# A change to a kernel

A Trainium2 kernel in Tile for eight cores. Each change is traced through the code before it is run; then its result is given, and at the end why.

## The inputs

From the reference program:

~~~python
D_MODEL = 2048
BATCH = 1
SEQ = 256
DEPTH = 2
HEAD_DIM = 64
ATTN_WIDTH = D_MODEL // 2
N_Q_HEADS = ATTN_WIDTH // HEAD_DIM
N_KV_HEADS = N_Q_HEADS // 4
Q_PER_KV = N_Q_HEADS // N_KV_HEADS
KV_WIDTH = N_KV_HEADS * HEAD_DIM
WINDOW = 128
ATTN_BLOCK = 128
SSM_WIDTH = D_MODEL - ATTN_WIDTH
SSM_HEAD_DIM = 64
SSM_HEADS = SSM_WIDTH // SSM_HEAD_DIM
SSM_GROUPS = 4
HEADS_PER_GROUP = SSM_HEADS // SSM_GROUPS
D_STATE = 128
CONV_WIDTH = 4
CHUNK = 128
CONV_CH = SSM_WIDTH + 2 * SSM_GROUPS * D_STATE
MIX_WIDTH = ATTN_WIDTH + SSM_WIDTH
SPLIT_SIZES = (ATTN_WIDTH, KV_WIDTH, KV_WIDTH, SSM_WIDTH, CONV_CH, SSM_HEADS)
IN_PROJ_WIDTH = sum(SPLIT_SIZES)
SPLIT_POINTS = tuple(int(s) for s in np.cumsum(SPLIT_SIZES)[:-1])
D_FF = ((8 * D_MODEL // 3 + 255) // 256) * 256
EPS = 1e-6
DT_MIN = 0.001
DT_MAX = 0.1
kernel_name = 'hybrid_swa_sink_mamba2_parallel_heads'
_drawn_inputs = setup_float32
def setup_float32(seed: int = 0) -> dict:
    key = jax.random.key(0)
    ks = jax.random.split(key, 20)
    f32 = jnp.float32
    def nrm(k, shape, scale):
        return jax.random.normal(k, shape, f32) * scale
    log_dt = jax.random.uniform(ks[9], (DEPTH, SSM_HEADS), f32,
                                float(np.log(DT_MIN)), float(np.log(DT_MAX)))
    dt0 = jnp.exp(log_dt)
    dt_bias = dt0 + jnp.log(-jnp.expm1(-dt0))
    return {
        'x': nrm(ks[0], (BATCH, SEQ, D_MODEL), 1.0),
        'attn_norm_w': 1.0 + nrm(ks[1], (DEPTH, D_MODEL), 0.02),
        'w_in': nrm(ks[2], (DEPTH, D_MODEL, IN_PROJ_WIDTH), D_MODEL ** -0.5),
        'q_norm_w': 1.0 + nrm(ks[3], (DEPTH, HEAD_DIM), 0.02),
        'k_norm_w': 1.0 + nrm(ks[4], (DEPTH, HEAD_DIM), 0.02),
        'sinks': nrm(ks[5], (DEPTH, N_Q_HEADS), 0.5),
        'conv_w': nrm(ks[6], (DEPTH, CONV_WIDTH, CONV_CH), CONV_WIDTH ** -0.5),
        'conv_b': nrm(ks[7], (DEPTH, CONV_CH), 0.02),
        'dt_bias': dt_bias,
        'a_log': jnp.log(jax.random.uniform(ks[8], (DEPTH, SSM_HEADS), f32, 1.0, 16.0)),
        'd_skip': 1.0 + nrm(ks[10], (DEPTH, SSM_HEADS), 0.1),
        'ssm_norm_w': 1.0 + nrm(ks[11], (DEPTH, SSM_WIDTH), 0.02),
        'w_out': nrm(ks[12], (DEPTH, MIX_WIDTH, D_MODEL), MIX_WIDTH ** -0.5),
        'ffn_norm_w': 1.0 + nrm(ks[13], (DEPTH, D_MODEL), 0.02),
        'w_gate': nrm(ks[14], (DEPTH, D_MODEL, D_FF), D_MODEL ** -0.5),
        'w_up': nrm(ks[15], (DEPTH, D_MODEL, D_FF), D_MODEL ** -0.5),
        'w_down': nrm(ks[16], (DEPTH, D_FF, D_MODEL), D_FF ** -0.5),
    }
def setup_float32(seed=0):
    import zlib
    import numpy as np
    out = dict(_drawn_inputs(seed))
    spreads = {}
    factors = {'q_norm_w': 8.0,
     'k_norm_w': 8.0,
     'sinks': 87.978,
     'ssm_norm_w': 3.326,
     'ffn_norm_w': 3.181}
    for name, (base, spread) in spreads.items():
        noise = np.random.default_rng([zlib.crc32(name.encode()), seed]).standard_normal(out[name].shape)
        drawn = base * np.exp(spread * noise) if base else spread * noise
        out[name] = __import__('jax').numpy.asarray(drawn.astype(out[name].dtype))
    for name, factor in factors.items():
        out[name] = (out[name] * factor).astype(out[name].dtype)
    return out
def setup_inputs():
    return {k: jnp.asarray(v).astype(jnp.bfloat16) for k, v in setup_float32(0).items()}
~~~

## The kernel

This version passes the check below.

~~~python
import numpy as np
from concourse import mybir
import concourse.bass as bass
BF = mybir.dt.bfloat16
F16 = mybir.dt.float16
F32 = mybir.dt.float32
ACT = mybir.ActivationFunctionType
ALU = mybir.AluOpType
AX = mybir.AxisListType
MESH = ("core_a", "core_b", "hbm")
P = 128
EPS = 1e-6
NIN = 578
HALF = 289
def input_shard_spec():
    return {
        "w_in": (None, None, MESH),
        "w_out": (None, None, MESH),
        "w_gate": (None, None, MESH),
        "w_up": (None, None, MESH),
        "w_down": (None, None, MESH),
        "ffn_norm_w": (None, MESH),
        "ssm_norm_w": (None, MESH),
        "sinks": (None, MESH),
        "dt_bias": (None, MESH),
        "a_log": (None, MESH),
        "d_skip": (None, MESH),
    }
def bc(ap, dim, n):
    shape = list(ap.shape)
    shape[dim] = n
    return ap.broadcast_to(shape)
def _const_tables():
    r = np.arange(P)[:, None]
    j = np.arange(2 * P)[None, :]
    dist = P + r - j
    valid = (dist >= 0) & (dist < P)
    distv = np.where(valid, dist, 0).astype(np.float32)
    neg = np.where(valid, 0.0, -1e30).astype(np.float32)
    tri = (np.arange(P)[:, None] <= np.arange(P)[None, :]).astype(np.float32)
    ident = np.eye(P, dtype=np.float32)
    import ml_dtypes
    big = np.concatenate([distv, neg, tri, ident], axis=1).astype(ml_dtypes.bfloat16)
    percore = np.zeros((8, 12), np.float32)
    for c in range(8):
        for i in range(2):
            percore[c, i] = -(2.0 ** (-8.0 * (2 * c + i + 1) / 16))
        percore[c, 2 + 2 * (c // 2): 4 + 2 * (c // 2)] = 1.0
    return big, percore.reshape(1, 96)
def kernel(tc, ins, outs):
    nc = tc.nc
    G = [list(range(8))]
    big_np, percore_np = _const_tables()
    big_d = nc.inline_tensor(big_np, name="const_big")
    pc_d = nc.inline_tensor(percore_np, name="const_percore")
    from contextlib import ExitStack
    es = ExitStack()
    with es:
        cp = es.enter_context(tc.sbuf_pool(name="const", bufs=1))
        wp = es.enter_context(tc.sbuf_pool(name="weights", bufs=1))
        gp = es.enter_context(tc.sbuf_pool(name="gath", bufs=1))
        sp = es.enter_context(tc.sbuf_pool(name="work", bufs=1))
        st_es = ExitStack()
        st = st_es.enter_context(tc.sbuf_pool(name="start", bufs=1))
        ps_big = es.enter_context(tc.psum_pool(name="psbig", bufs=4))
        ps_acc = es.enter_context(tc.psum_pool(name="psacc", bufs=1))
        ps_sm = es.enter_context(tc.psum_pool(name="pssm", bufs=3))
        V, S, T, GP = nc.vector, nc.scalar, nc.tensor, nc.gpsimd
        wide = [gp.tile([P, 2, 8 * 3 * P], BF, name=f"wide{b}") for b in range(2)]
        projg = [wide[b][:].rearrange("p a c -> p (a c)").bitcast(F16)[:, 0:8 * NIN].rearrange("p (r c) -> p r c", r=8)
                 for b in range(2)]
        projg = [projg, projg]
        ssg = [[gp.tile([P, 8, 1], F32, name=f"ssg{l}{b}") for b in range(2)] for l in range(2)]
        mixa = [[gp.tile([P, 8, P], BF, name=f"mixa{b}") for b in range(2)]] * 2
        mixs = [[gp.tile([P, 8, P], BF, name=f"mixs{b}") for b in range(2)]] * 2
        xg = [[gp.tile([P, 8, 2, P], BF, name=f"xg{i}{b}") for b in range(2)] for i in range(2)]
        xg = [xg[0], xg[1], xg[0]]
        xsg = [[gp.tile([P, 8, 1], F32, name=f"xsg{i}{b}") for b in range(2)] for i in range(3)]
        hg = [[[wide[b][:, g, :].rearrange("p (r c f) -> p r c f", r=8, c=3) for g in range(2)] for b in range(2)]] * 2
        og = [xg[1][b][:].rearrange("p r c f -> p r (c f)") for b in range(2)]
        shared = []
        for b in range(2):
            shared += [wide[b][:], xg[0][b][:], xg[1][b][:], mixa[0][b][:], mixs[0][b][:]]
            for l in range(2):
                shared += [ssg[l][b][:]]
            for i in range(3):
                shared += [xsg[i][b][:]]
        cc = es.enter_context(tc.collective(replica_groups=G, shared_outs=shared, sems=46))
        semi = iter(cc.sems)
        def ag(dst, src, pat="R p f -> S p R f"):
            sem = next(semi)
            inc = cc.remote_dma_broadcast_einops(dst, src, remote_sem=sem, repeat=pat)
            cc.wait_inc(sem, inc, acquire=[dst])
        xtok = [xg[1][b][:].rearrange("p r c f -> p (r c f)") for b in range(2)]
        table = st.tile([P, 768], BF, name="table")
        rowa = st.tile([32, P], BF, name="rowa")
        S.dma_start(out=rowa[:], in_=ins["attn_norm_w"].rearrange("l (k p) -> (l k) p", p=P))
        nc.sync.dma_start(out=xtok[0], in_=ins["x"][0, 0:P, :])
        S.dma_start(out=table[:], in_=big_d[:, :])
        nc.sync.dma_start(out=xtok[1], in_=ins["x"][0, P:2 * P, :])
        distv, negm, trib, identb0 = table[:, 0:256], table[:, 256:512], table[:, 512:640], table[:, 640:768]
        pid_v = V.partition_id()
        pid_act = S.partition_id()
        pid_pe = T.partition_id()
        wq = []
        def wload(out, in_):
            d = nc.sync.dma_start(out=out, in_=in_)
            if len(wq) >= 11:
                tc.add_manual_dep(d.ins, wq[-3].ins.name,
                                  mybir.DependencyInfo(mybir.DependencyClass.Sync, mybir.DependencyReason.DATA),
                                  reason="bounded weight queue")
            wq.append(d)
        def load_win(l):
            t = [wp.tile([P, 2, NIN], BF, name=f"win{k}", tag=f"win{k}") for k in range(8)]
            v = ins["w_in"][l].rearrange("(k p) c -> p k c", p=P)
            for k in range(8):
                wload(out=t[k][:], in_=v[:, 2 * k:2 * k + 2, :])
            return t
        def load_wout(l):
            t = [wp.tile([P, 4, 256], BF, name=f"wo{k}", tag=f"wo{k}") for k in range(4)]
            v = ins["w_out"][l].rearrange("(k p) c -> p k c", p=P)
            for k in range(4):
                wload(out=t[k][:], in_=v[:, 4 * k:4 * k + 4, :])
            return t
        def load_wgu(l):
            t = [wp.tile([P, 2, 2, 704], BF, name=f"wgu{k}", tag=f"wgu{k}") for k in range(8)]
            vg = ins["w_gate"][l].rearrange("(k p) c -> p k c", p=P)
            vu = ins["w_up"][l].rearrange("(k p) c -> p k c", p=P)
            for k in range(8):
                wload(out=t[k][:, :, 0, :], in_=vg[:, 2 * k:2 * k + 2, :])
                wload(out=t[k][:, :, 1, :], in_=vu[:, 2 * k:2 * k + 2, :])
            return t
        wdt = cp.tile([P, 8, 256], BF, name="wdt")
        GP.memset(wdt[64:128], 0.0)
        def load_wdn(l):
            t = [wp.tile([P, 5, 256], BF, name=f"wd{r}", tag=f"wd{r}") for r in range(8)]
            v = ins["w_down"][l].rearrange("(r q) c -> r q c", q=704)
            for r in range(8):
                wload(out=t[r][:], in_=v[r, 0:640, :].rearrange("(i p) c -> p i c", p=P))
            wload(out=wdt[0:64, :, :], in_=v[:, 640:704, :].rearrange("r p c -> p r c"))
            return t
        W = {}
        W["in", 0] = load_win(0)
        roww = st.tile([P, P], BF, name="roww")
        nc.sync.dma_start(out=roww[:], in_=ins["conv_w"].rearrange("l j (k p) -> (l j k) p", p=P))
        pid_gp = nc.sync.partition_id()
        cbo = cp.tile([1, 2, 3, P], BF, name="cbo")
        nc.sync.dma_start(out=cbo[0:1, :, 0, :], in_=ins["conv_b"][:, bass.ds(pid_gp * P, P)].unsqueeze(0))
        for i, off in ((1, 1024), (2, 1536)):
            nc.sync.dma_start(out=cbo[0:1, :, i, :], in_=ins["conv_b"][:, bass.ds((pid_gp // 2) * P + off, P)].unsqueeze(0))
        rowc = st.tile([10, P], BF, name="rowc")
        nc.sync.dma_start(out=rowc[0:2, :], in_=ins["ssm_norm_w"][:, :])
        nc.sync.dma_start(out=rowc[2:6, :], in_=ins["ffn_norm_w"].rearrange("l (k p) -> (l k) p", p=P))
        for i, n in enumerate(["q_norm_w", "k_norm_w"]):
            nc.sync.dma_start(out=rowc[6 + 2 * i:8 + 2 * i, :].rearrange("l (d c) -> l d c", d=2), in_=bc(ins[n][:, :].unsqueeze(1), 1, 2))
        hb = cp.tile([P, 4, 4], BF, name="hb")
        for i, n in enumerate(["sinks", "dt_bias", "a_log", "d_skip"]):
            nc.sync.dma_start(out=hb[:, i, :], in_=bc(ins[n].rearrange("l h -> (l h)").unsqueeze(0), 0, P))
        pcall = st.tile([P, 96], F32, name="pcall")
        nc.sync.dma_start(out=pcall[:], in_=bc(pc_d[:, :], 0, P))
        W["out", 0] = load_wout(0)
        W["gu", 0] = load_wgu(0)
        W["dn", 0] = load_wdn(0)
        identb = cp.tile([P, P], BF, name="identb")
        V.tensor_copy(identb[:], identb0)
        identh = cp.tile([P, P], F16, name="identh")
        V.tensor_copy(identh[:], identb0)
        onesf = cp.tile([P, 1], F32, name="onesf")
        GP.memset(onesf[:], 1.0)
        onesb = cp.tile([P, P], BF, name="onesb")
        GP.memset(onesb[:], 1.0)
        mhalf = cp.tile([P, 4], F32, name="mhalf")
        GP.memset(mhalf[:], -0.5)
        def rsqrt(out, ss, n, cnt):
            t_ = sp.tile([P, 4], F32, name="rsq", tag="rsq", bufs=4)
            V.tensor_scalar(t_[:, 0:n], ss, cnt * EPS, None, ALU.add)
            GP.tensor_tensor(out, t_[:, 0:n], mhalf[:, 0:n], ALU.pow)
        cola = cp.tile([P, 32], F32, name="cola")
        colp = ps_sm.tile([P, 32], BF, name="sm", tag="sm")
        T.transpose(colp[:], rowa[:], identb[0:32, 0:32])
        V.tensor_copy(cola[:], colp[:])
        hT = [xg[0][b][:].rearrange("p r c f -> p (r c) f").bitcast(F16) for b in range(2)]
        xres = cp.tile([P, 2, 256], F32, name="xres")
        xn0 = st.tile([P, 2048], F16, name="xn0")
        xn = [[xn0[:, 0:1024], xn0[:, 1024:2048]],
              [mixa[0][b][:].rearrange("p r f -> p (r f)").bitcast(F16) for b in range(2)]]
        for b in range(2):
            ss0 = sp.tile([P, 2], F32, name="ss0", bufs=2)
            S.activation(xn[b][0], xtok[b][:, 0:1024], ACT.Square, accum_out=ss0[:, 0:1])
            V.scalar_tensor_tensor(xn[b][1], xtok[b][:, 1024:2048], 1.0, xtok[b][:, 1024:2048],
                                   ALU.mult, ALU.mult, accum_out=ss0[:, 1:2])
            sst = sp.tile([P, 1], F32, name="sst", bufs=2)
            V.scalar_tensor_tensor(sst[:], ss0[:, 0:1], 2048 * EPS, ss0[:, 1:2], ALU.add, ALU.add)
            r = sp.tile([P, 1], F32, name="rs0", bufs=2)
            GP.tensor_tensor(r[:], sst[:], mhalf[:, 0:1], ALU.pow)
            for hh in range(2):
                V.tensor_scalar(xn[b][hh], xtok[b][:, hh * 1024:(hh + 1) * 1024], r[:], 2048 ** 0.5, ALU.mult, ALU.mult)
            for q in range(4):
                tp = ps_sm.tile([P, 4, P], F16, name="sm", tag="sm")
                for i in range(4):
                    k = 4 * q + i
                    T.transpose(tp[:, i, :], xn[b][k // 8][:, (k % 8) * P:(k % 8 + 1) * P], identh[:])
                V.tensor_tensor(hT[b][:, 4 * q:4 * q + 4, :], tp[:],
                                bc(cola[:, 4 * q:4 * q + 4].unsqueeze(2), 2, P), ALU.mult)
        def residual():
            for b in range(2):
                tp = ps_sm.tile([P, 2, P], BF, name="sm", tag="sm")
                for i in range(2):
                    T.transpose(tp[:, i, :], xtok[b][:, bass.ds(pid_pe * 256 + i * P, P)], identb[:])
                S.copy(xres[:, :, b * P:(b + 1) * P], tp[:])
        def in_mm(l, bs, lhs):
            w = W["in", l]
            acc = {}
            for b in bs:
                for h in range(2):
                    acc[b, h] = ps_big.tile([P, HALF], F32, name="big", tag="big")
            for k in range(16):
                for b in bs:
                    for h in range(2):
                        T.matmul(acc[b, h][:], lhs(b, k), w[k // 2][:, k % 2, h * HALF:(h + 1) * HALF],
                                 start=k == 0, stop=k == 15)
            return acc
        def in_send(l, b, acc, rs):
            msg = sp.tile([P, NIN], F16, name="pmsg", tag="pmsg", bufs=2)
            for h in range(2):
                if rs is None:
                    S.activation(msg[:, h * HALF:(h + 1) * HALF], acc[b, h][:], ACT.Copy)
                else:
                    S.activation(msg[:, h * HALF:(h + 1) * HALF], acc[b, h][:], ACT.Copy, scale=rs)
            ag(projg[l][b], msg[:])
        tri = cp.tile([P, P], F32, name="tri")
        trs = cp.tile([P, P], F32, name="trs")
        tri8 = cp.tile([P, P], BF, name="tri8")
        hbf = cp.tile([P, 4, 4], F32, name="hbf")
        dtb = lambda l: hbf[:, 1, 2 * l:2 * l + 2]
        nega = cp.tile([P, 4], F32, name="nega")
        bias = cp.tile([P, 2, 256], F32, name="bias")
        pcb = cp.tile([P, 12], F32, name="pcb")
        pmask = pcb[:, 2:10]
        diag = [cp.tile([P, 3, 4, P], BF, name=f"diag{l}") for l in range(2)]
        dfull = [cp.tile([P, 2, 64], F32, name=f"dfull{l}") for l in range(2)]
        qkw = cp.tile([P, 2], F32, name="qkw")
        colw = cp.tile([P, P], F32, name="colw")
        colt = cp.tile([P, 3, 8], F32, name="colt")
        colc = cp.tile([P, 10], F32, name="colc")
        colown = cp.tile([P, 2], F32, name="colown")
        ssmw = cp.tile([P, 2], F32, name="ssmw")
        tb = [cp.tile([P, 2, 257], F32, name=f"t{b}") for b in range(2)]
        def consts():
            V.tensor_copy(tri[:], trib)
            V.tensor_scalar(trs[:], trib, -1.0, 1.0, ALU.mult, ALU.add)
            V.tensor_scalar(tri8[:], trib, 0.125, None, ALU.mult)
            V.tensor_copy(hbf[:], hb[:])
            S.activation(nega[:], hb[:, 2, :], ACT.Exp)
            V.tensor_scalar(nega[:], nega[:], -1.0, None, ALU.mult)
            V.tensor_copy(pcb[:], pcall[:, bass.ds(pid_v * 12, 12)])
            for h in range(2):
                V.scalar_tensor_tensor(bias[:, h, :], distv, pcb[:, h:h + 1], negm, ALU.mult, ALU.add)
            cwp = ps_sm.tile([P, P], BF, name="sm", tag="sm")
            T.transpose(cwp[:], roww[:], identb[:])
            V.tensor_copy(colw[:], cwp[:])
            wv = colw[:].rearrange("p (r k) -> p r k", k=16)
            for i, o in enumerate([pid_v, pid_v // 2 + 8, pid_v // 2 + 12]):
                V.tensor_copy(colt[:, i, :], wv[:, :, bass.ds(o, 1)].rearrange("p r k -> p (r k)"))
            ccp = ps_sm.tile([P, 10], BF, name="sm", tag="sm")
            T.transpose(ccp[:], rowc[:], identb[0:10, 0:10])
            V.tensor_copy(colc[:], ccp[:])
            V.tensor_copy(colown[:], cola[:, bass.ds(pid_v * 2 + 16, 2)])
            V.tensor_scalar(ssmw[:], colc[:, 0:2], 16.0, None, ALU.mult)
            V.scalar_tensor_tensor(qkw[:], colc[:, 6:8], 8.0, colc[:, 8:10], ALU.mult, ALU.mult)
            layer_consts(0)
        def layer_consts(l):
            for i in range(3):
                for j in range(4):
                    V.tensor_scalar(diag[l][:, i, j, :], identb[:], colt[:, i, l * 4 + j:l * 4 + j + 1], None, ALU.mult)
            V.tensor_scalar(dfull[l][:], bc(hbf[:, 3, 2 * l:2 * l + 2].unsqueeze(2), 2, 64), 0.5, None, ALU.mult)
        xc = [cp.tile([P, 3, 3 + 256], F16, name=f"xc{l}") for l in range(2)]
        kT = [cp.tile([64, 256], F16, name=f"kT{l}") for l in range(2)]
        state = [cp.tile([P, P], BF, name=f"state{l}") for l in range(2)]
        vv = [cp.tile([P, 2, 64], F16, name=f"vv{l}") for l in range(2)]
        def mk(b):
            def wt(shape, dt, name):
                return sp.tile(shape, dt, name=name, tag=f"{name}{b}")
            return wt
        def attention(l, b):
            wt = mk(b)
            pg = projg[l][b].rearrange("p r c -> p (r c)")
            qd = pg[:, bass.ds(pid_v * P, P)]
            kd = pg[:, bass.ds((pid_v // 2) * 64 + 1024, 64)]
            vd = pg[:, bass.ds((pid_v // 2) * 64 + 1280, 64)]
            qk = wt([P, 3, 64], F32, "qk")
            V.tensor_copy(qk[:, 0:2, :].rearrange("p a c -> p (a c)"), qd)
            V.tensor_copy(qk[:, 2, :], kd)
            sq = sp.tile([P, 3, 64], F32, name="sq", tag="sq")
            V.tensor_tensor(sq[:], qk[:], qk[:], ALU.mult)
            ss = wt([P, 3], F32, "qss")
            V.tensor_reduce(ss[:], sq[:], AX.X, ALU.add)
            rs = wt([P, 3], F32, "qrs")
            rsqrt(rs[:], ss[:], 3, 64)
            V.tensor_copy(vv[l][:, b, :], vd)
            for h in range(2):
                V.tensor_copy(tb[b][:, h, 256:257], hbf[:, 0, 2 * l + h:2 * l + h + 1])
            qn = wt([P, 3, 64], F16, "qn")
            V.tensor_tensor(qn[:], qk[:], bc(rs[:].unsqueeze(2), 2, 64), ALU.mult)
            tp = ps_sm.tile([64, 3, P], F16, name="sm", tag="sm")
            for i in range(3):
                T.transpose(tp[:, i, :], qn[:, i, :], identh[:])
            qT = wt([64, 2, P], F16, "qT")
            V.tensor_scalar(qT[:], tp[:, 0:2, :], qkw[0:64, l:l + 1], None, ALU.mult)
            S.copy(kT[l][:, b * P:(b + 1) * P], tp[:, 2, :])
            k0 = 0 if b else P
            nk = 256 - k0
            sc = ps_big.tile([P, 2, 256], F32, name="big", tag="big")
            t = tb[b]
            m = wt([P, 2], F32, "m")
            for h in range(2):
                T.matmul(sc[:, h, 0:nk], qT[:, h, :], kT[l][:, 0:nk], start=True, stop=True)
            for h in range(2):
                V.tensor_tensor_reduce(t[:, h, k0:256], sc[:, h, 0:nk], bias[:, h, k0:256], 1.0,
                                       hbf[:, 0, 2 * l + h:2 * l + h + 1], ALU.add, ALU.max, m[:, h:h + 1])
            nm = wt([P, 2], F32, "nm")
            V.tensor_scalar(nm[:], m[:], -1.0, None, ALU.mult)
            pr = wt([P, 2, 258], F16, "pr")
            den = wt([P, 2], F32, "den")
            for h in range(2):
                S.activation(pr[:, h, k0:257], t[:, h, k0:257], ACT.Exp, bias=nm[:, h:h + 1], accum_out=den[:, h:h + 1])
            rden = wt([P, 2], F32, "rden")
            V.reciprocal(rden[:], den[:])
            pn = wt([P, 2, 256], F16, "pn")
            for h in range(2):
                V.tensor_scalar(pn[:, h, k0:256], pr[:, h, k0:256], rden[:, h:h + 1], None, ALU.mult)
            nb = nk // P
            po = ps_sm.tile([P, 512], F32, name="sm", tag="sm")
            pt = po[:, 0:256].bitcast(F16).rearrange("p (h k c) -> p h k c", h=2, k=2)
            ov = po[:, 256:384]
            for h in range(2):
                for kb in range(nb):
                    c0 = k0 + kb * P
                    T.transpose(pt[:, h, kb, :], pn[:, h, c0:c0 + P], identh[:])
            pT = wt([P, 2, 2, P], F16, "pT")
            S.copy(pT[:, :, 0:nb, :], pt[:, :, 0:nb, :])
            for h in range(2):
                for kb in range(nb):
                    T.matmul(ov[h * 64:h * 64 + 64, :], vv[l][:, (b - nb + 1) + kb, :], pT[:, h, kb, :],
                             start=kb == 0, stop=kb == nb - 1)
            om = wt([P, P], BF, "om")
            S.copy(om[:], ov)
            ag(mixa[l][b][:], om[:])
        def ssm(l, b):
            wt = mk(b)
            pg = projg[l][b].rearrange("p r c -> p (r c)")
            tp = ps_sm.tile([P, 3, P], F16, name="sm", tag="sm")
            for i, off in enumerate([2560, 3584, 4096]):
                o = (pid_pe * P + off) if i == 0 else ((pid_pe // 2) * P + off)
                T.transpose(tp[:, i, :], pg[:, bass.ds(o, P)], identh[:])
            if b == 0:
                GP.memset(xc[l][:, :, 0:3], 0.0)
            S.copy(xc[l][:, :, 3 + b * P:3 + (b + 1) * P], tp[:])
            dr = wt([P, 2], F32, "dr")
            V.tensor_tensor(dr[:], pg[:, bass.ds(pid_v * 2 + 4608, 2)], dtb(l), ALU.add)
            ab = wt([P, 2], F32, "ab")
            V.scalar_tensor_tensor(ab[:], dr[:], -1.0, dr[:], ALU.mult, ALU.max)
            u = wt([P, 2], F32, "u")
            S.activation(u[:], ab[:], ACT.Exp, scale=-1.0)
            y = wt([P, 2], F32, "y0")
            V.tensor_scalar(y[:], u[:], -0.3069, 1.0, ALU.mult, ALU.add)
            V.tensor_tensor(y[:], y[:], u[:], ALU.mult)
            e = wt([P, 2], F32, "e")
            S.activation(e[:], y[:], ACT.Exp, scale=-1.0)
            zd_a = pg[:, bass.ds(pid_act * P + 1536, P)]
            zd_v = pg[:, bass.ds(pid_v * P + 1536, P)]
            zt = wt([P, P], F32, "zt")
            S.activation(zt[:], zd_a, ACT.Tanh, scale=0.5)
            cv = ps_big.tile([P, 4, P], F32, name="big", tag="big")
            ni = 4 if b == 0 else 3
            for i in (1, 2, 0, 3)[0:ni]:
                ch = 1 if i == 3 else i
                cb_ = cbo[0:1, l, ch, :]
                on_ = onesb[0:1, :]
                for j in range(4):
                    win = xc[l][:, ch, b * P + j:b * P + j + P]
                    dg = diag[l][:, ch, j, :]
                    if i in (0, 3):
                        T.matmul(cv[:, i, :], win, dg, start=j == 0, stop=False)
                    else:
                        T.matmul(cv[:, i, :], dg, win, start=j == 0, stop=False)
                if i in (0, 3):
                    T.matmul(cv[:, i, :], on_, cb_, start=False, stop=True)
                else:
                    T.matmul(cv[:, i, :], cb_, on_, start=False, stop=True)
            w = wt([P, 2], F32, "w")
            V.scalar_tensor_tensor(w[:], u[:], 1.0, e[:], ALU.add, ALU.mult)
            wd = wt([P, 2], F32, "wdn")
            V.tensor_scalar(wd[:], w[:], 0.5, 0.5, ALU.mult, ALU.add)
            wr = wt([P, 2], F32, "wr")
            V.reciprocal(wr[:], wd[:])
            V.scalar_tensor_tensor(w[:], w[:], -1.0, wr[:], ALU.add, ALU.mult)
            V.tensor_tensor(y[:], y[:], w[:], ALU.add)
            dt = wt([P, 2], F32, "dt")
            V.scalar_tensor_tensor(dt[:], dr[:], 0.0, y[:], ALU.max, ALU.add)
            dta = wt([P, 2], F32, "dta")
            V.tensor_tensor(dta[:], dt[:], nega[:, 2 * l:2 * l + 2], ALU.mult)
            dtab = wt([P, 2, P], F32, "dtab")
            V.tensor_tensor(dtab[:], bc(trs[:].unsqueeze(1), 1, 2), bc(dta[:].unsqueeze(2), 2, P), ALU.mult)
            s1 = ps_big.tile([P, 512], F32, name="big", tag="big")
            seg = s1[:, 0:256].rearrange("p (h c) -> p h c", h=2)
            cb, ccp = s1[:, 256:384], s1[:, 384:388]
            for h in range(2):
                T.matmul(seg[:, h, :], dtab[:, h, :], tri[:], start=True, stop=True)
            T.matmul(ccp[:, 0:2], tri[:], dta[:], start=True, stop=True)
            T.matmul(ccp[:, 2:4], trs[:], dta[:], start=True, stop=True)
            th = wt([P, 4, P], F32, "th")
            cs = wt([P, 4, P], BF, "cs")
            S.activation(th[:, 0:ni, :], cv[:, 0:ni, :], ACT.Tanh, scale=0.5)
            V.scalar_tensor_tensor(cs[:, 0:ni, :], th[:, 0:ni, :], 1.0, cv[:, 0:ni, :], ALU.add, ALU.mult)
            dec = dtab
            S.activation(dec[:], seg, ACT.Exp)
            ex = wt([P, 4], F32, "ex")
            S.activation(ex[:], ccp, ACT.Exp)
            T.matmul(cb, cs[:, 1, :], cs[:, 2, :], start=True, stop=True)
            cbm = wt([P, P], F32, "cbm")
            V.tensor_tensor(cbm[:], cb, tri8[:], ALU.mult)
            xsv = cs[:, 0, :].rearrange("p (h c) -> p h c", h=2)
            xdt = wt([P, 2, 64], BF, "xdt")
            V.tensor_tensor(xdt[:], xsv, bc(dt[:].unsqueeze(2), 2, 64), ALU.mult)
            mm = wt([P, 2, P], BF, "mm")
            V.tensor_tensor(mm[:], dec[:], bc(cbm[:].unsqueeze(1), 1, 2), ALU.mult)
            xd = wt([P, 2, 64], F32, "xd")
            GP.tensor_tensor(xd[:], xsv, dfull[l][:], ALU.mult)
            sz = wt([P, P], F32, "sz")
            V.scalar_tensor_tensor(sz[:], zt[:], 1.0, zd_v, ALU.add, ALU.mult)
            s2 = ps_sm.tile([P, 4, P], F32, name="sm", tag="sm")
            yp, yo = [s2[:, i, :].rearrange("p (h c) -> p h c", h=2) for i in range(2)]
            stp = s2[:, 2, :]
            for h in range(2):
                T.matmul(yp[:, h, :], mm[:, h, :], xdt[:, h, :], start=True, stop=True)
            y1 = xd
            if b == 1:
                T.matmul(s2[:, 1, :], cs[:, 2, :], state[l][:], start=True, stop=True)
                for h in range(2):
                    V.scalar_tensor_tensor(xd[:, h, :], yo[:, h, :], ex[:, h:h + 1], xd[:, h, :], ALU.mult, ALU.add)
            V.tensor_tensor(y1[:], yp, xd[:], ALU.add)
            g = wt([P, P], F32, "g")
            V.scalar_tensor_tensor(g[:], y1[:].rearrange("p h c -> p (h c)"), 0.5, sz[:], ALU.mult, ALU.mult)
            gj = sp.tile([P, 3, 64], F32, name="sq", tag="sq")[:, 0:2, :].rearrange("p a c -> p (a c)")
            gss = wt([P, 1], F32, "gss")
            S.activation(gj, g[:], ACT.Square, accum_out=gss[:])
            ag(ssg[l][b][:], gss[:])
            if b == 0:
                xe = wt([P, 2, 64], BF, "xe")
                GP.tensor_tensor(xe[:], xdt[:], bc(ex[:, 2:4].unsqueeze(2), 2, 64), ALU.mult)
                T.matmul(stp, cs[:, 3, :], xe[:].rearrange("p h c -> p (h c)"), start=True, stop=True)
                S.activation(state[l][:], stp, ACT.Copy, scale=0.125)
            def fin():
                gj2 = wt([P, 8], F32, "gj2")
                gs = wt([P, 1], F32, "gs")
                V.tensor_tensor_reduce(gj2[:], ssg[l][b][:, :, 0], pmask, 1.0, 256 * EPS, ALU.mult, ALU.add, gs[:])
                gr = wt([P, 1], F32, "gr")
                GP.tensor_tensor(gr[:], gs[:], mhalf[:, 0:1], ALU.pow)
                gn = wt([P, P], BF, "gn")
                V.tensor_scalar(gn[:], g[:], gr[:], None, ALU.mult)
                gt = ps_sm.tile([P, P], BF, name="sm", tag="sm")
                T.transpose(gt[:], gn[:], identb[:])
                gm = wt([P, P], BF, "gm")
                V.tensor_scalar(gm[:], gt[:], ssmw[:, l:l + 1], None, ALU.mult)
                ag(mixs[l][b][:], gm[:])
            return fin
        def new_x(b, acc, wcol, i):
            xr = xres[:, :, b * P:(b + 1) * P]
            V.tensor_tensor(xr, xr, acc[:], ALU.add)
            xm = lp.tile([P, 2, P], BF, name="xm")
            for c in range(2):
                V.tensor_scalar(xm[:, c, :], xres[:, c, b * P:(b + 1) * P], wcol[:, c:c + 1], None, ALU.mult)
            ag(xg[i][b][:], xm[:], "R p c f -> S p R c f")
            sq = lp.tile([P, 2, P], F32, name="xsq", bufs=1)
            S.activation(sq[:], xr, ACT.Square)
            sps = ps_sm.tile([P, 1], F32, name="sm", tag="sm")
            for c in range(2):
                T.matmul(sps[:], sq[:, c, :], onesf[:], start=c == 0, stop=c == 1)
            sm = sp.tile([P, 1], F32, name="xsm")
            V.tensor_copy(sm[:], sps[:])
            ag(xsg[i][b][:], sm[:])
        def x_rstd(b, i):
            s = sp.tile([P, 1], F32, name="xss")
            V.tensor_reduce(s[:], xsg[i][b][:, :, 0], AX.X, ALU.add)
            r = sp.tile([P, 1], F32, name="xrs", bufs=2)
            rsqrt(r[:], s[:], 1, 2048)
            V.tensor_scalar(r[:], r[:], 2048 ** 0.5, None, ALU.mult)
            return r
        def out_proj(l, b):
            w = W["out", l]
            acc = ps_acc.tile([P, 2, P], F32, name="acc", tag="acc")
            for c in range(2):
                for k in range(16):
                    src = mixa[l][b][:, k, :] if k < 8 else mixs[l][b][:, k - 8, :]
                    T.matmul(acc[:, c, :], w[k // 4][:, k % 4, c * P:(c + 1) * P], src, start=k == 0, stop=k == 15)
            new_x(b, acc, colc[:, 2 + 2 * l:4 + 2 * l], 2 * l)
        hnorm = {}
        def ffn_norm(l, b):
            r = x_rstd(b, 2 * l)
            dg = lp.tile([P, P], BF, name="dg")
            V.tensor_scalar(dg[:], identb[:], r[:], None, ALU.mult)
            rp = ps_sm.tile([P, P], F32, name="sm", tag="sm")
            T.matmul(rp[:], onesb[:], dg[:], start=True, stop=True)
            rb = lp.tile([P, P], BF, name="rb")
            S.copy(rb[:], rp[:])
            hn = xg[2 * l][b][:].rearrange("p r c f -> p (r c) f")
            for q in range(4):
                V.tensor_tensor(hn[:, 4 * q:4 * q + 4, :], hn[:, 4 * q:4 * q + 4, :],
                                bc(rb[:].unsqueeze(1), 1, 4), ALU.mult)
            hnorm[b] = hn
        def gate_up(l, b, g):
            w = W["gu", l]
            hn = hnorm[b]
            gate = ps_big.tile([P, 3, P], F32, name="big", tag="big")
            up = ps_big.tile([P, 2 if g else 3, P], F32, name="big", tag="big")
            hm = lp.tile([P, 3, P], BF, name="hm")
            n = 2 if g else 3
            for i in range(n):
                j = 3 * g + i
                for u, dst in ((0, gate), (1, up)):
                    for k in range(16):
                        T.matmul(dst[:, i, :], w[k // 2][:, k % 2, u, j * P:(j + 1) * P], hn[:, k, :],
                                 start=k == 0, stop=k == 15)
            if g:
                for k in range(16):
                    for u in range(2):
                        T.matmul(gate[u * 64:u * 64 + 64, 2, :], w[k // 2][:, k % 2, u, 640:704], hn[:, k, :],
                                 start=k == 0, stop=k == 15)
            ft = lp.tile([P, 3, P], F32, name="ft")
            fa = ft
            S.activation(ft[:, 0:n, :], gate[:, 0:n, :], ACT.Tanh, scale=0.5)
            V.scalar_tensor_tensor(fa[:, 0:n, :], ft[:, 0:n, :], 1.0, gate[:, 0:n, :], ALU.add, ALU.mult)
            V.scalar_tensor_tensor(hm[:, 0:n, :], fa[:, 0:n, :], 0.5, up[:, 0:n, :], ALU.mult, ALU.mult)
            if g:
                GP.memset(hm[64:128, 2, :], 0.0)
                S.activation(ft[0:64, 2, :], gate[0:64, 2, :], ACT.Tanh, scale=0.5)
                V.scalar_tensor_tensor(fa[0:64, 2, :], ft[0:64, 2, :], 1.0, gate[0:64, 2, :], ALU.add, ALU.mult)
                fu = lp.tile([64, P], F32, name="fu", bufs=1)
                S.copy(fu[:], gate[64:128, 2, :])
                V.scalar_tensor_tensor(hm[0:64, 2, :], fa[0:64, 2, :], 0.5, fu[:], ALU.mult, ALU.mult)
            ag(hg[l][b][g], hm[:], "R p c f -> S p R c f")
        def down(l, b):
            w = W["dn", l]
            acc = ps_acc.tile([P, 2, P], F32, name="acc", tag="acc")
            for c in range(2):
                cs = slice(c * P, (c + 1) * P)
                steps = [(w[r][:, i, cs], hg[l][b][0][:, r, i, :]) for r in range(8) for i in range(3)]
                steps += [(w[r][:, 3 + i, cs], hg[l][b][1][:, r, i, :]) for r in range(8) for i in range(2)]
                steps += [(wdt[:, r, cs], hg[l][b][1][:, r, 2, :]) for r in range(8)]
                for n, (a, x) in enumerate(steps):
                    T.matmul(acc[:, c, :], a, x, start=n == 0, stop=n == len(steps) - 1)
            if l == 0:
                new_x(b, acc, colown[:], 1)
            else:
                fin = lp.tile([P, 2, P], BF, name="fin")
                V.tensor_tensor(fin[:], xres[:, :, b * P:(b + 1) * P], acc[:], ALU.add)
                ft = ps_sm.tile([P, 2, P], BF, name="sm", tag="sm")
                for c in range(2):
                    T.transpose(ft[:, c, :], fin[:, c, :], identb[:])
                fo = lp.tile([P, 2 * P], BF, name="fo")
                V.tensor_copy(fo[:], ft[:].rearrange("p c f -> p (c f)"))
                ag(og[b], fo[:])
                nc.sync.dma_start(out=outs[0][0, b * P:(b + 1) * P, :], in_=og[b].rearrange("p r f -> p (r f)"))
        def in_proj1(b):
            xv = xg[1][b][:].rearrange("p r c f -> p (r c) f")
            r = x_rstd(b, 1)
            acc = in_mm(1, [b], lambda _b, k: xv[:, k, :])
            in_send(1, b, acc, r[:])
        acc = in_mm(0, [0], lambda b, k: hT[b][:, k, :])
        in_send(0, 0, acc, None)
        acc = in_mm(0, [1], lambda b, k: hT[b][:, k, :])
        in_send(0, 1, acc, None)
        residual()
        consts()
        W["in", 1] = load_win(1)
        st_es.close()
        lp = es.enter_context(tc.sbuf_pool(name="late", bufs=2, reuse_waits="tile"))
        f0 = ssm(0, 0)
        attention(0, 0)
        f0()
        layer_consts(1)
        f1 = ssm(0, 1)
        attention(0, 1)
        f1()
        out_proj(0, 0)
        ffn_norm(0, 0)
        out_proj(0, 1)
        W["out", 1] = load_wout(1)
        gate_up(0, 0, 0)
        gate_up(0, 0, 1)
        ffn_norm(0, 1)
        down(0, 0)
        gate_up(0, 1, 0)
        in_proj1(0)
        gate_up(0, 1, 1)
        W["gu", 1] = load_wgu(1)
        f0 = ssm(1, 0)
        attention(1, 0)
        f0()
        down(0, 1)
        W["dn", 1] = load_wdn(1)
        out_proj(1, 0)
        ffn_norm(1, 0)
        in_proj1(1)
        gate_up(1, 0, 0)
        f1 = ssm(1, 1)
        attention(1, 1)
        f1()
        gate_up(1, 0, 1)
        out_proj(1, 1)
        ffn_norm(1, 1)
        down(1, 0)
        gate_up(1, 1, 0)
        gate_up(1, 1, 1)
        down(1, 1)
~~~

## The check

Each version is built for the chip and then run in the instruction-level simulator with its race detector on. The run must end, and the outputs must be finite and agree with the reference within bounds. A version can fail by a data race, a semaphore race, a deadlock, NaN or inf, wrong values, a read of memory that it has not written, or a refusal by the build. The simulator fills memory that was never written with NaN and refuses most reads of bytes that still belong to an earlier tile. Tile gives a tile its slot at its first write; tiles of one tag take their slots in the order in which the code first writes them, while other ready work may be reordered; a deadlock over slots is found when the kernel is built.

## Change 1, to the kernel above

~~~diff
--- before.py
+++ after.py
@@ -91,13 +91,25 @@
             sem = next(semi)
             inc = cc.remote_dma_broadcast_einops(dst, src, remote_sem=sem, repeat=pat)
             cc.wait_inc(sem, inc, acquire=[dst])
-        xtok = [xg[1][b][:].rearrange("p r c f -> p (r c f)") for b in range(2)]
+        xtok = [wp.tile([P, 2048], BF, name=f"xtok{b}", tag=f"wgu{7 - b}") for b in range(2)]
+        xn = [wp.tile([P, 2048], F16, name=f"xn{b}", tag=f"wgu{5 - b}") for b in range(2)]
+        hT = [wp.tile([P, 16, P], F16, name=f"hT{b}", tag=f"wgu{3 - b}") for b in range(2)]
         table = st.tile([P, 768], BF, name="table")
         rowa = st.tile([32, P], BF, name="rowa")
+        roww = st.tile([P, P], BF, name="roww")
+        rowc = st.tile([10, P], BF, name="rowc")
+        hb = cp.tile([P, 4, 4], BF, name="hb")
+        pcall = st.tile([P, 96], F32, name="pcall")
+        nc.sync.dma_start(out=xtok[0][:], in_=ins["x"][0, 0:P, :])
         S.dma_start(out=rowa[:], in_=ins["attn_norm_w"].rearrange("l (k p) -> (l k) p", p=P))
-        nc.sync.dma_start(out=xtok[0], in_=ins["x"][0, 0:P, :])
         S.dma_start(out=table[:], in_=big_d[:, :])
-        nc.sync.dma_start(out=xtok[1], in_=ins["x"][0, P:2 * P, :])
+        nc.sync.dma_start(out=xtok[1][:], in_=ins["x"][0, P:2 * P, :])
+        S.dma_start(out=roww[:], in_=ins["conv_w"].rearrange("l j (k p) -> (l j k) p", p=P))
+        for i, n in enumerate(["sinks", "dt_bias", "a_log", "d_skip"]):
+            GP.dma_start(out=hb[:, i, :], in_=bc(ins[n].rearrange("l h -> (l h)").unsqueeze(0), 0, P))
+        GP.dma_start(out=pcall[:], in_=bc(pc_d[:, :], 0, P))
+        for i, n in enumerate(["q_norm_w", "k_norm_w"]):
+            GP.dma_start(out=rowc[6 + 2 * i:8 + 2 * i, :].rearrange("l (d c) -> l d c", d=2), in_=bc(ins[n][:, :].unsqueeze(1), 1, 2))
         distv, negm, trib, identb0 = table[:, 0:256], table[:, 256:512], table[:, 512:640], table[:, 640:768]
         pid_v = V.partition_id()
         pid_act = S.partition_id()
@@ -141,26 +153,14 @@
             return t
         W = {}
         W["in", 0] = load_win(0)
-        roww = st.tile([P, P], BF, name="roww")
-        nc.sync.dma_start(out=roww[:], in_=ins["conv_w"].rearrange("l j (k p) -> (l j k) p", p=P))
-        pid_gp = nc.sync.partition_id()
-        cbo = cp.tile([1, 2, 3, P], BF, name="cbo")
-        nc.sync.dma_start(out=cbo[0:1, :, 0, :], in_=ins["conv_b"][:, bass.ds(pid_gp * P, P)].unsqueeze(0))
-        for i, off in ((1, 1024), (2, 1536)):
-            nc.sync.dma_start(out=cbo[0:1, :, i, :], in_=ins["conv_b"][:, bass.ds((pid_gp // 2) * P + off, P)].unsqueeze(0))
-        rowc = st.tile([10, P], BF, name="rowc")
         nc.sync.dma_start(out=rowc[0:2, :], in_=ins["ssm_norm_w"][:, :])
         nc.sync.dma_start(out=rowc[2:6, :], in_=ins["ffn_norm_w"].rearrange("l (k p) -> (l k) p", p=P))
-        for i, n in enumerate(["q_norm_w", "k_norm_w"]):
-            nc.sync.dma_start(out=rowc[6 + 2 * i:8 + 2 * i, :].rearrange("l (d c) -> l d c", d=2), in_=bc(ins[n][:, :].unsqueeze(1), 1, 2))
-        hb = cp.tile([P, 4, 4], BF, name="hb")
-        for i, n in enumerate(["sinks", "dt_bias", "a_log", "d_skip"]):
-            nc.sync.dma_start(out=hb[:, i, :], in_=bc(ins[n].rearrange("l h -> (l h)").unsqueeze(0), 0, P))
-        pcall = st.tile([P, 96], F32, name="pcall")
-        nc.sync.dma_start(out=pcall[:], in_=bc(pc_d[:, :], 0, P))
+        pid_sp = nc.sync.partition_id()
+        cbo = cp.tile([1, 2, 3, P], BF, name="cbo")
+        nc.sync.dma_start(out=cbo[0:1, :, 0, :], in_=ins["conv_b"][:, bass.ds(pid_sp * P, P)].unsqueeze(0))
+        for i, off in ((1, 1024), (2, 1536)):
+            nc.sync.dma_start(out=cbo[0:1, :, i, :], in_=ins["conv_b"][:, bass.ds((pid_sp // 2) * P + off, P)].unsqueeze(0))
         W["out", 0] = load_wout(0)
-        W["gu", 0] = load_wgu(0)
-        W["dn", 0] = load_wdn(0)
         identb = cp.tile([P, P], BF, name="identb")
         V.tensor_copy(identb[:], identb0)
         identh = cp.tile([P, P], F16, name="identh")
@@ -179,27 +179,31 @@
         colp = ps_sm.tile([P, 32], BF, name="sm", tag="sm")
         T.transpose(colp[:], rowa[:], identb[0:32, 0:32])
         V.tensor_copy(cola[:], colp[:])
-        hT = [xg[0][b][:].rearrange("p r c f -> p (r c) f").bitcast(F16) for b in range(2)]
         xres = cp.tile([P, 2, 256], F32, name="xres")
-        xn0 = st.tile([P, 2048], F16, name="xn0")
-        xn = [[xn0[:, 0:1024], xn0[:, 1024:2048]],
-              [mixa[0][b][:].rearrange("p r f -> p (r f)").bitcast(F16) for b in range(2)]]
         for b in range(2):
             ss0 = sp.tile([P, 2], F32, name="ss0", bufs=2)
-            S.activation(xn[b][0], xtok[b][:, 0:1024], ACT.Square, accum_out=ss0[:, 0:1])
-            V.scalar_tensor_tensor(xn[b][1], xtok[b][:, 1024:2048], 1.0, xtok[b][:, 1024:2048],
-                                   ALU.mult, ALU.mult, accum_out=ss0[:, 1:2])
             sst = sp.tile([P, 1], F32, name="sst", bufs=2)
-            V.scalar_tensor_tensor(sst[:], ss0[:, 0:1], 2048 * EPS, ss0[:, 1:2], ALU.add, ALU.add)
+            if b == 0:
+                S.activation(xn[b][:, 0:1024], xtok[b][:, 0:1024], ACT.Square, accum_out=ss0[:, 0:1])
+                V.scalar_tensor_tensor(xn[b][:, 1024:2048], xtok[b][:, 1024:2048], 1.0, xtok[b][:, 1024:2048],
+                                       ALU.mult, ALU.mult, accum_out=ss0[:, 1:2])
+                V.scalar_tensor_tensor(sst[:], ss0[:, 0:1], 2048 * EPS, ss0[:, 1:2], ALU.add, ALU.add)
+            else:
+                S.activation(xn[b][:], xtok[b][:], ACT.Square, accum_out=ss0[:, 0:1])
+                V.tensor_scalar(sst[:], ss0[:, 0:1], 2048 * EPS, None, ALU.add)
             r = sp.tile([P, 1], F32, name="rs0", bufs=2)
             GP.tensor_tensor(r[:], sst[:], mhalf[:, 0:1], ALU.pow)
-            for hh in range(2):
-                V.tensor_scalar(xn[b][hh], xtok[b][:, hh * 1024:(hh + 1) * 1024], r[:], 2048 ** 0.5, ALU.mult, ALU.mult)
+            V.tensor_scalar(xn[b][:], xtok[b][:], r[:], 2048 ** 0.5, ALU.mult, ALU.mult)
             for q in range(4):
                 tp = ps_sm.tile([P, 4, P], F16, name="sm", tag="sm")
                 for i in range(4):
                     k = 4 * q + i
-                    T.transpose(tp[:, i, :], xn[b][k // 8][:, (k % 8) * P:(k % 8 + 1) * P], identh[:])
+                    T.transpose(tp[:, i, :], xn[b][:, k * P:(k + 1) * P], identh[:])
+                if q == 2:
+                    for i in range(4):
+                        k = 4 * q + i
+                        S.activation(hT[b][:, k, :], tp[:, i, :], ACT.Copy, scale=cola[:, k:k + 1])
+                    continue
                 V.tensor_tensor(hT[b][:, 4 * q:4 * q + 4, :], tp[:],
                                 bc(cola[:, 4 * q:4 * q + 4].unsqueeze(2), 2, P), ALU.mult)
         def residual():
@@ -272,7 +276,11 @@
         def layer_consts(l):
             for i in range(3):
                 for j in range(4):
-                    V.tensor_scalar(diag[l][:, i, j, :], identb[:], colt[:, i, l * 4 + j:l * 4 + j + 1], None, ALU.mult)
+                    sc_ = colt[:, i, l * 4 + j:l * 4 + j + 1]
+                    if l:
+                        S.activation(diag[l][:, i, j, :], identb[:], ACT.Copy, scale=sc_)
+                    else:
+                        V.tensor_scalar(diag[l][:, i, j, :], identb[:], sc_, None, ALU.mult)
             V.tensor_scalar(dfull[l][:], bc(hbf[:, 3, 2 * l:2 * l + 2].unsqueeze(2), 2, 64), 0.5, None, ALU.mult)
         xc = [cp.tile([P, 3, 3 + 256], F16, name=f"xc{l}") for l in range(2)]
         kT = [cp.tile([64, 256], F16, name=f"kT{l}") for l in range(2)]
@@ -572,6 +580,8 @@
         acc = in_mm(0, [1], lambda b, k: hT[b][:, k, :])
         in_send(0, 1, acc, None)
         residual()
+        W["gu", 0] = load_wgu(0)
+        W["dn", 0] = load_wdn(0)
         consts()
         W["in", 1] = load_win(1)
         st_es.close()
~~~

### Trace

1. Hunks in order.
 - Hunk 1: `xtok`, `xn`, `hT` leave `xg[1]`, `xn0`/`mixa[0]` and `xg[0]` and become `wp` tiles with tags `wgu7/6`, `wgu5/4`, `wgu3/2`. `roww`, `rowc`, `hb`, `pcall` are declared earlier. The `roww` load goes to `S`; the `hb`, `pcall` and `rowc[6:10]` loads go to `GP`.
 - Hunk 2: the old copies of those loads go, `cbo` is loaded after `rowc[0:6]` with `pid_sp`, and the first `load_wgu(0)`/`load_wdn(0)` go.
 - Hunk 3: the old views go. The row sum of squares for b=1 becomes one ScalarE pass. The scale becomes one VectorE op per b. The q=2 quarter of `hT` is written by four ScalarE copies.
 - Hunk 4: `diag[1]` is built on ScalarE.
 - Hunk 5: `load_wgu(0)`/`load_wdn(0)` now follow `residual()`.

2. Do the new tiles fit their tags? A `wgu` tile is `[P, 2, 2, 704]` bf16: 2*2*704*2 = 5632 bytes per partition. `xtok` is 2048*2 = 4096, `xn` 4096, `hT` 16*128*2 = 4096. A tag's slot is the largest of its tiles, so the eight slots stay 5632 bytes. `st` loses the 4096 bytes of `xn0`; `cp` only declares `hb` sooner. Space does not grow.

3. Who holds each slot, and does the second owner wait for all of the first's readers? With bufs=1 the pairs are:
 - `wgu7`: `xtok[0]`, then t[7]
 - `wgu6`: `xtok[1]`, then t[6]
 - `wgu5`: `xn[0]`, then t[5]
 - `wgu4`: `xn[1]`, then t[4]
 - `wgu3`: `hT[0]`, then t[3]
 - `wgu2`: `hT[1]`, then t[2]

 t[0] and t[1] have no earlier owner. The last readers of `xtok` are the transposes in `residual()`, of `xn` the transposes of the b loop, and of `hT` the matmuls of `in_mm(0, [1], ...)` and `in_mm(0, [0], ...)`. In code order all stand before `W["gu", 0] = load_wgu(0)`, so the new first writes come after the old tiles' accesses, and Tile makes the release depend on all accessors. Had the load stayed in its old place, t[7] would have come after `xtok[0]` but before its readers; hunk 5 moves it past them.

4. Can the sync queue now lock? Its order is: x loads, eight `win` pieces, `rowc[0:6]`, `cbo`, four `wo`, then sixteen `wgu` pieces, nine `wdn` pieces, and `win(1)`. The t[2] load waits for `in_mm(0,[1])`. That needs `hT[1]`, hence `xtok[1]`, `cola` (from `rowa`, on `S`) and `win` pieces, all issued ahead. t[6] and t[7] wait for `residual()`, which needs `identb` and `xtok`. `consts()` reads `roww`, `rowc`, `hb`, `pcall`, all issued earlier, and `cbo` is ahead too. No producer of a waited item stands behind the waiter.

5. The bound `tc.add_manual_dep(d.ins, wq[-3].ins.name, ...)`: the `wq` order is still win 0-7, wo 8-11, wgu 12-27, wdn 28-36, then `win(1)`. Entry 11 depends on entry 8, entry 12 on 9, and so on; each edge points backward. `win(1)` cannot be pulled ahead of the `wgu` pieces it is chained to, since each piece is chained to one three earlier. Its slots are released by `in_mm(0, ...)`. No cycle.

6. Second writes into one `wgu` tile: t[k] gets `[:, :, 0, :]` and then `[:, :, 1, :]`. Both belong to the new tile and are disjoint. The first carries the slot wait and the issuing queue waits before passing on to the second, which therefore issues after it. All 2816 elements are written before `gate_up`.

7. `rowc` has ten rows. GP writes 6:8 at i=0 and 8:10 at i=1; sync writes 0:2 and 2:6. The transpose reads all ten, in `consts()`, later in code. Disjoint partitions, all written. `hb[:, i, :]` for i=0..3 fills `hb`; `pcall` is filled by one DMA of 96 values. No transpose occurs here, so the Pool queue is allowed: the Trainium skill lists plain DMAs from GpSimd as software-generated descriptors. Stride-0 sources are reads, and a source may repeat.

8. b=0, first trip: ScalarE writes `xn[0][:, 0:1024]` and `ss0[:, 0:1]`, VectorE writes the other half and `ss0[:, 1:2]`, and `sst` adds both. b=1: ScalarE squares 2048 columns with `accum_out=ss0[:, 0:1]`, then `V.tensor_scalar(sst[:], ss0[:, 0:1], 2048 * EPS, None, ALU.add)`. Is the unwritten `ss0[:, 1:2]` read? Only the b=0 branch reads that column, so no NaN enters. The sum is the same quantity in fp32, and squares of unit-normal inputs stay far under fp16's maximum. The scaling overwrites the whole 2048 columns, ordered after the squares as an overlapping write.

9. Transposes: k = 0 reads columns 0:128, k = 9 reads 1152:1280, k = 15 reads 1920:2048, matching the old half-split. For q=2, k = 8..11: `S.activation(hT[b][:, k, :], tp[:, i, :], ACT.Copy, scale=cola[:, k:k + 1])`. ScalarE may read fp16 in PSUM, and a per-partition pointer scale is legal. `continue` skips the VectorE product for that quarter alone, so `hT` k = 0..15 is written once each. Does ScalarE meet VectorE in one bank? Each q has its own `tp`, padded to a bank; the release of a `sm` slot depends on all its readers.

10. Indexing of names: `residual` reads `xtok[b][:, bass.ds(pid_pe * 256 + i * P, P)]`, now on a 2-D tile of 2048 columns; core 7, i=1 ends at 7*256+256 = 2048. `lhs` takes `hT[b][:, k, :]`, shape [128,128] fp16. No remaining line uses `xn0` or `pid_gp`.

11. `xg[0]`, `xg[1]` and `mixa[0]` lose their early local contents. Does anything read them before a gather? `out_proj` reads `mixa` after its `ag`; `ffn_norm` and `in_proj1` read `xg` after `new_x`, each with `acquire=[dst]`. Removing local accesses removes an overlap with remote writes. The `ag` calls and their 46 available semaphores are unchanged.

12. `layer_consts(1)` copies the bf16 identity with a fp32 pointer scale into bf16 `diag[1]`: diagonal entries equal the VectorE result, zeros stay zero. `colt` columns 4..7 were written in `consts()`. Layer 1's `ssm` reads follow.

13. Weighing: no fault follows from any step. The riskiest access is the weight load into `wgu2..wgu7` over `hT`, `xn` and `xtok`. It is closed by `W["gu", 0] = load_wgu(0)` standing after `residual()`, with no needed sync transfer behind it. A pass is expected; the remaining doubt is the builder's handling of the new Pool-queue loads.

Verdict before the run: it passes the check (chance of passing: 84 in 100).

### Result

The version passed the check.

## Why change 1 passed

A near version deadlocked:

~~~text
concourse.bass_interp.DeadlockException: Deadlock detected!
Tile xn0_143 (needed by I-263, InstActivation from kernel.py::189) is waiting for a slot of tag 'wgu5' of pool 'weights' (bufs=1); all of that tag's slots are held by wgu5_210.
Tile wgu6_211 (needed by I-225, InstDMACopy from kernel.py::119) is waiting for a slot of tag 'wgu6' (without tag= or offset=, a tile's tag is its name) of pool 'weights' (bufs=1); all of that tag's slots are held by xtok1_142.
Tile wgu7_212 (needed by I-227, InstDMACopy from kernel.py::119) is waiting for a slot of tag 'wgu7' (without tag= or offset=, a tile's tag is its name) of pool 'weights' (bufs=1); all of that tag's slots are held by xtok0_141.
[cut]
~~~

From that version to this one:

~~~diff
--- before.py
+++ after.py
@@ -162,6 +162,4 @@
             nc.sync.dma_start(out=cbo[0:1, :, i, :], in_=ins["conv_b"][:, bass.ds((pid_sp // 2) * P + off, P)].unsqueeze(0))
         W["out", 0] = load_wout(0)
-        W["gu", 0] = load_wgu(0)
-        W["dn", 0] = load_wdn(0)
         identb = cp.tile([P, P], BF, name="identb")
         V.tensor_copy(identb[:], identb0)
@@ -583,4 +581,6 @@
         in_send(0, 1, acc, None)
         residual()
+        W["gu", 0] = load_wgu(0)
+        W["dn", 0] = load_wdn(0)
         consts()
         W["in", 1] = load_win(1)
~~~

The weak point is the six `wgu` slots that the change lends to `xtok`, `xn` and `hT`. The pool `weights` has bufs=1, so each tag has one slot, and Tile hands it out at the first write, in code order within the tag. `W["gu", 0] = load_wgu(0)` after `residual()` puts the first writes of the weight tiles behind the first writes and all reads of the borrowed tiles: the transposes of `xn[b]`, the `in_mm` matmuls on `hT[b]`, and the last reads of `xtok[b]` in `residual()`.

The near version kept that call right after `load_wout(0)`. Its `xtok` loads stood earlier, so `xtok0_141` and `xtok1_142` hold their slots while `wgu7_212` and `wgu6_211` wait. But `xn` and `hT` are first written in the later b loop, so the weight tile came first: `wgu5_210` holds `wgu5`, and `xn0_143`, needed by the activation I-263, waits. `wgu5_210` is read only by `gate_up`, far downstream of `xn[0]`; `xtok` is not released until the loop and `residual()` read it. That closes the cycle. The two versions differ only in where `load_wgu(0)` and `load_wdn(0)` stand, so the move is what cures it.

On a chip. No chip run of this version is shown, and a pass in the simulator leaves that open.

The trace in hindsight. The forecast was right. Steps 3 and 4 decided it: the slot pairs, and the absence of a producer behind a waiter on the sync queue. Two statements say too little.

Step 3, on the old place: "t[7] would have come after `xtok[0]` but before its readers". True for `wgu7` and `wgu6`, but for `wgu5` to `wgu2` the weight tile would be first written before `xn` or `hT`, as `wgu5_210` shows.

Step 11: "the 46 available semaphores are unchanged" holds, but "each with `acquire=[dst]`" does not say where: the line stands in `ag`, which `new_x` calls.

Recounted: 5632 and 4096 bytes, eight `win`, four `wo`, sixteen `wgu` and nine `wdn` loads agree. The result settles the doubt in step 13 about the Pool-queue loads, in the build and the simulator only.

To carry over. When temporaries borrow the bufs=1 tags of weight tiles, check for every tag that the weight's first write stands in code after both the temporary's first write and its last read, including temporaries whose first write comes later than their `tile()` call.
